# A change to a kernel

A Trainium2 kernel in Tile. Each change is traced through the code before it is run; then its result is given, and at the end why.

## The inputs

From the reference program:

~~~python
D_MODEL = 1024
BATCH = 1
SEQ = 1024
DEPTH = 2
PLE_DIM = 256
ROPE_THETA = 500000.0
MAX_POS_OFFSET = 4096
A_HEAD_DIM = 64
A_HEADS = D_MODEL // (2 * A_HEAD_DIM)
A_ROT = A_HEAD_DIM // 4
A_PATTERNS = ((128, 1), (512, 4), (2048, 16))
B_HEADS = D_MODEL // 128
B_Q_LORA = 3 * D_MODEL // 8
B_KV_LORA = D_MODEL // 4
B_NOPE = 64
B_ROPE = 32
B_V = 64
C_HEAD_DIM = 64
C_HEADS = D_MODEL // (2 * C_HEAD_DIM)
C_ROT = C_HEAD_DIM // 4
D_FF = 256 * math.ceil(8 * D_MODEL / 3 / 256)
CONV_WIDTH = 3
Q_BLOCK = 128
LN_EPS = 1e-5
RMS_EPS = 1e-6
NEG_INF = -1e30
N_AB = (DEPTH + 1) // 2
N_C = DEPTH // 2
ALPHA = (2 * DEPTH) ** 0.25
BETA = (8 * DEPTH) ** -0.25
A_WIDTH = A_HEADS * A_HEAD_DIM
AB_IN = 3 * A_WIDTH + B_Q_LORA + B_KV_LORA + B_ROPE
AB_MIX = A_WIDTH + B_HEADS * B_V
C_QK = C_HEADS * 2 * C_HEAD_DIM
C_MIX = C_HEADS * 2 * C_HEAD_DIM
kernel_name = "hybrid_dilated_mla_diff_encoder"
~~~

The reference program's inputs, by name, type and shape:

~~~text
x: float32 [1, 1024, 1024]
p: float32 [2, 1, 1024, 256]
positions: int32 [1, 1024]
ab_w_in: float32 [1, 1024, 2208]
ab_q_norm: float32 [1, 384]
ab_w_q_up: float32 [1, 384, 768]
ab_kv_norm: float32 [1, 256]
ab_w_kv_up: float32 [1, 256, 1024]
ab_w_out: float32 [1, 1024, 1024]
c_w_qkv: float32 [1, 1024, 3072]
c_lambda: float32 [1, 4, 64]
c_subln: float32 [1, 128]
c_w_out: float32 [1, 1024, 1024]
ln_mix_g: float32 [2, 1024]
ln_mix_b: float32 [2, 1024]
ffn_w_gate: float32 [2, 1024, 2816]
ffn_w_up: float32 [2, 1024, 2816]
ffn_conv_w: float32 [2, 3, 2816]
ffn_conv_b: float32 [2, 2816]
ffn_w_down: float32 [2, 2816, 1024]
ln_ffn_g: float32 [2, 1024]
ln_ffn_b: float32 [2, 1024]
ple_w_gate: float32 [2, 1024, 1024]
ple_w_proj: float32 [2, 256, 1024]
~~~

## The kernel

This version passes the check below. Parts that the changes do not touch are left out, as marked.

~~~python
import math
from contextlib import ExitStack
import concourse.bass as bass
import concourse.tile as tile
from concourse import bass_utils, mybir
from concourse._compat import with_exitstack
F32 = mybir.dt.float32
F32R = mybir.dt.float32r
I32 = mybir.dt.int32
AF = mybir.ActivationFunctionType
ALU = mybir.AluOpType
AX = mybir.AxisListType
P = 128
NT = 8
NK = 8
NF = 22
# ... lines 17 to 22 left out
PE_SLOTS = ((15, 5, 0), (6, 1, 0))
# ... lines 24 to 26 left out
def tile_hybrid_encoder(
    ctx: ExitStack,
    tc: tile.TileContext,
    x_in: bass.AP,
# ... lines 31 to 51 left out
    w_gate: bass.AP,
    w_up: bass.AP,
# ... lines 54 to 56 left out
    w_pp: bass.AP,
    out: bass.AP,
):
    nc = tc.nc
    cp = ctx.enter_context(tc.tile_pool(name="cp", bufs=1))
    sm = ctx.enter_context(tc.tile_pool(name="sm", bufs=6))
    up = ctx.enter_context(tc.tile_pool(name="up", bufs=N_UNITS))
    ps = ctx.enter_context(tc.tile_pool(name="ps", bufs=2, space=bass.MemoryType.PSUM))
    dr = ctx.enter_context(tc.tile_pool(name="dr", bufs=1, space=bass.MemoryType.DRAM))
    count = [0]
    def nm(s):
        count[0] += 1
        return f"{s}_{count[0]}"
    def unit(s, shape, dt=F32):
        return up.tile(shape, dt, tag="u", name=nm(s))
    def runit(s, shape):
# ... lines 73 to 84 stand in the diff
    def new_region(kb):
        if region[0] is not None:
            region[0].close()
        region[0] = Region(kb)
    def rtile(s, shape, dt=F32R):
        return region[0].tile(s, shape, dt)
    def small(s, shape, dt=F32, bufs=6):
        return sm.tile(shape, dt, tag=s, name=nm(s), bufs=bufs)
    def mid1(s, shape, dt=F32, tag="nat"):
        return sm.tile(shape, dt, tag=tag, name=nm(s), bufs=3 if tag == "nat" else 2)
    def mid2(s, shape, dt=F32):
        return sm.tile(shape, dt, tag="mid2", name=nm(s), bufs=4)
    def big(s, shape, dt=F32):
        return sm.tile(shape, dt, tag="big", name=nm(s), bufs=1)
    def bank(s):
        return ps.tile([P, 512], F32, tag="b", name=nm(s), bufs=4)
    def banks2(s):
        return ps.tile([P, 1024], F32, tag="s", name=nm(s), bufs=2)
# ... lines 103 to 110 left out
    def lo_part(lo, src, hi):
        nc.vector.tensor_tensor(lo, src, f32(hi), op=ALU.subtract)
    def split(raw, h, l, hi=None, lo=None):
        if hi is nc.scalar:
            nc.scalar.copy(h, raw)
        else:
            pool_copy(h, raw)
        (lo or nc.vector).tensor_tensor(l, raw, f32(h), op=ALU.subtract)
    def load_split(dram, shape, s, make=runit, hi=None, lo=None):
        r = region[0].raw(s + "r", shape)
        nc.sync.dma_start(out=r, in_=dram)
        h, l = make(s + "h", shape), make(s + "l", shape)
        split(r, h, l, hi, lo)
# ... lines 124 to 142 left out
    def rope_tables():
# ... lines 144 to 157 left out
        c2 = 1.9350051879882812e-3
        c3 = two_pi - c1 - c2
        res = []
        for quarter, shift in ((0.0, 0.0), (0.25, math.pi / 2)):
            k = mid2("k", shp)
# ... lines 163 to 165 left out
            nc.vector.tensor_scalar(k, k, big_c, None, op0=ALU.subtract)
            for j, c in enumerate((c1, c2, c3)):
# ... lines 168 to 172 left out
            res.append(r)
# ... lines 174 to 181 left out
    def rope(src, dst, c2, s2, n, half):
        shp = [P, n, 2 * half]
        t1 = small("rope1", shp, bufs=2)
        t2 = small("rope2", shp, bufs=2)
        cb = c2.unsqueeze(1).to_broadcast(shp)
        sb = s2.unsqueeze(1).to_broadcast(shp)
        eng = nc.gpsimd
        eng.tensor_tensor(t1, src, cb, op=ALU.mult)
# ... lines 190 to 196 left out
    convt = cp.tile([P, 2, NF, 4], F32, name="convt")
# ... lines 198 to 201 left out
    def constants():
# ... lines 203 to 212 left out
        nc.vector.tensor_tensor(neglam, lam2[:, 1:2], lam2[:, 0:1], op=ALU.subtract)
        nc.vector.tensor_scalar(neglam, neglam, LAM_INIT, None, op0=ALU.subtract)
    mix = [dr.tile([NK, P, 1024], F32, name=f"mix{i}") for i in range(2)]
    pes = [dr.tile([NT, P, 1024], F32, name=f"pes{i}") for i in range(2)]
    xres = dr.tile([NT, P, 1024], F32, name="xres")
    xmid = [dr.tile([NT, P, 1024], F32, name=f"xmid{i}") for i in range(2)]
    gated = [dr.tile([NF, P, 1024], F32, name=f"gated{i}") for i in range(2)]
    def transposed(xn, put):
        for b in range(2):
            pt = blocks(bank("xt"))
            for j in range(4):
                k = 4 * b + j
                transpose(pt[:, j, :], xn[:, k * P:(k + 1) * P])
            put(b, pt)
    class XTok:
        def __init__(self):
            self.h, self.l, self.raw = [None] * NT, [None] * NT, {}
        def put(self, t, xn):
            self.h[t] = runit("xth", [P, NK, P])
            self.l[t] = runit("xtl", [P, NK, P])
            def put(b, pt):
                h, l = self.h[t][:, 4 * b:4 * b + 4, :], self.l[t][:, 4 * b:4 * b + 4, :]
                nc.scalar.copy(h, pt)
                lo_part(l, pt, h)
            transposed(xn, put)
        def begin(self, t, blk):
            raw = unit("x0r", [P, NK, P])
            self.h[t], self.l[t] = runit("xth", [P, NK, P]), runit("xtl", [P, NK, P])
            blk.w = []
            for i in range(4):
                ks = slice(2 * i, 2 * i + 2)
                nc.sync.dma_start(out=raw[:, ks], in_=xT_in[t, :, ks])
                blk.load_part(i, True)
                nc.scalar.copy(self.h[t][:, ks], raw[:, ks])
                lo_part(self.l[t][:, ks], raw[:, ks], self.h[t][:, ks])
        def load(self, t):
            self.raw[t] = unit("x0r", [P, NK, P])
            nc.sync.dma_start(out=self.raw[t], in_=xT_in[t])
        def split(self, t):
            self.h[t], self.l[t] = runit("xth", [P, NK, P]), runit("xtl", [P, NK, P])
            raw = self.raw.pop(t)
            nc.scalar.copy(self.h[t], raw)
            lo_part(self.l[t], raw, self.h[t])
        def tok(self, k, t):
            return self.h[t][:, k, :], self.l[t][:, k, :]
    def add(o, a, b, op=ALU.add, eng=None):
        (eng or nc.vector).tensor_tensor(f32(o), f32(a), f32(b), op=op)
    def split_value(v, h, l, hi=None):
        if hi is nc.gpsimd:
            pool_copy(h, v)
        else:
            nc.scalar.copy(h, v)
        lo_part(l, v, h)
    class XSeven:
        def __init__(self):
            self.h, self.l, self.t2 = {}, {}, None
        def make(self, name, n=2):
            for x in (self.h, self.l):
                x.setdefault(name, []).extend(runit("x" + name, [P, 2, 512]) for _ in range(n))
        def put(self, t, xn):
            if t == 0:
                self.make("b00")
                self.make("b10")
            if t == 4:
                self.make("t1")
                self.make("b11")
                self.t2 = [unit("t2", [P, 2, 512]) for _ in range(2)]
            if t >= 4:
                t1 = mid2("t1", [P, 4, P])
            def put(b, pt):
                for j in range(2):
                    src, at = pt[:, 2 * j:2 * j + 2, :], (slice(None), slice(None), tk(t))
                    if t < 4 or b == 1:
                        name = ("b00" if b == 0 else "b10") if t < 4 else "b11"
                        h, l = self.h[name][j][at], self.l[name][j][at]
                        nc.scalar.copy(h, src)
                        lo_part(l, src, h)
                    v = t1[:, 2 * j:2 * j + 2, :] if t >= 4 else None
                    if t >= 4 and b == 0:
                        add(v, src, self.h["b00"][j][at], ALU.subtract)
                        add(v, v, self.l["b00"][j][at], ALU.subtract)
                        split_value(v, self.h["t1"][j][at], self.l["t1"][j][at])
# ... lines 295 to 315 stand in the diff
        def __init__(self):
            self.h = [runit("pth", [P, 4, 256]) for _ in range(2)]
            self.l = [runit("ptl", [P, 4, 256]) for _ in range(2)]
        def put(self, t, pr):
            sl = slice((t % 2) * P, (t % 2) * P + P)
            def put(b, pt):
                nc.scalar.copy(self.h[b][:, :, sl], pt)
                lo_part(self.l[b][:, :, sl], pt, self.h[b][:, :, sl])
            transposed(pr, put)
        def terms(self):
            return [(k, self.h[k // 4][:, k % 4, :], self.l[k // 4][:, k % 4, :]) for k in range(NK)]
    class PTA:
        def __init__(self, t):
            self.hf, self.base = t // 4, (t % 4) // 2
            self.h = [runit("pth", [P, 4, 256]), runit("pth", [P, 3, 256])]
# ... lines 331 to 334 left out
        def put(self, t, e):
            sl = slice((t % 2) * P, (t % 2) * P + P)
            lo, n = other_tiles(t)
            for x, first, blk, m in ((0, 0, 0, 4), (1, 4, lo - self.base, n)):
                pt = blocks(bank("xt"))
                for j in range(m):
                    transpose(pt[:, j, :], e[:, (first + j) * P:(first + j + 1) * P])
                h, l = self.h[x][:, blk:blk + m, sl], self.l[x][:, blk:blk + m, sl]
                nc.scalar.copy(h, pt[:, 0:m, :])
                lo_part(l, pt[:, 0:m, :], h)
# ... lines 345 to 347 left out
    def other_tiles(t):
        lo, hi = max(t % 4 - 1, 0), min(t % 4 + 1, 3)
        return lo, hi - lo + 1
    def exp_rows(dst, s, negmax, l):
        nc.scalar.activation(dst, s, AF.Exp, bias=negmax, scale=1.0, accum_out=l)
    def av_pair(vat, odd, pt, oT, q4):
        po = bank("av")[:, 0:256]
        terms = pt.terms()
        for n, (k, h, l) in enumerate(terms):
            nc.tensor.matmul(po, lhsT=vat(k), rhs=h, start=n == 0, stop=False)
            nc.tensor.matmul(po, lhsT=vat(k), rhs=l, start=False, stop=n == len(terms) - 1)
        m, c = (slice(64, 128), slice(0, 64)) if odd else (slice(0, 64), slice(64, 128))
        tmp = mid1("avt", [P, 256], tag="avt")
        nc.scalar.copy(tmp[m, :], po[c, :])
        nc.vector.tensor_tensor(oT[m, q4 * 256:q4 * 256 + 256], po[m, :], tmp[m, :], op=ALU.add)
    class Plan:
        def __init__(self):
            self.at = {}
        def add(self, slot, place, *steps):
            self.at.setdefault((slot, place), []).extend(steps)
        def spread(self, steps, first, last):
            n = last - first + 1
            for j, step in enumerate(steps):
                self.add(first + j * n // len(steps), "mid", step)
        def run(self, slot, place):
            for step in self.at.get((slot, place), ()):
                step()
    def pipeline(items, plan):
        n = len(items)
        items[0].prep()
        items[1].prep()
        items[2].prep()
        plan.run(-1, "first")
        items[0].a()
        plan.run(-1, "last")
        pending = None
        for i in range(n):
            plan.run(i, "first")
            if i + 1 < n:
                items[i + 1].a()
            if i + 3 < n:
                items[i + 3].prep()
            plan.run(i, "mid")
            if pending is not None:
                pending.c()
                pending = None
            items[i].b()
            if items[i].t % 2 == 1:
                pending = items[i]
            plan.run(i, "last")
        pending.c()
    class Block64:
        def __init__(self, xt, wdram, is_a):
            self.xt, self.wdram, self.is_a = xt, wdram, is_a
# ... lines 402 to 404 left out
        def load(self, idle=False):
            self.w = []
            for i in range(4):
                self.load_part(i, idle or self.is_a)
        def load_part(self, i, idle):
            if idle:
                hi, lo = nc.gpsimd if i % 2 else nc.scalar, nc.vector
            else:
                hi, lo = nc.gpsimd, nc.gpsimd if i else nc.vector
# ... lines 414 to 420 left out
        def project(self, t, lag=1):
# ... lines 422 to 428 left out
            for k in range(NK):
                xh, xl = self.xt.tok(k, t)
                wh, wl = self.w[k // 2]
# ... lines 432 to 475 left out
    class ItemA:
# ... lines 477 to 509 left out
        def c(self):
            if self.j == 0 and self.t == 1:
                self.st["oT"] = unit("oT", [P, 1024])
            oT = self.st["oT"]
# ... lines 514 to 517 left out
    class BlockB:
# ... lines 519 to 523 left out
        def steps(self):
            out = []
            if self.pr % 2 == 0:
                out += [self.g.load] + [lambda t=t: self.g.project(t) for t in range(NT)]
            out.append(self.load)
            out += [lambda t=t: self.project(t) for t in range(NT)]
            return out
        def load(self):
            self.w = self.cT.gain_split(w_kvup[self.pr], [P, 2, 256], 3, "wk")
# ... lines 533 to 562 left out
    class GroupB:
# ... lines 564 to 566 left out
        def load(self):
            self.w = (self.cT.gain_split(w_qup[self.g, :, 0:2, :], [P, 2, 384], 0, "wq")
                      + self.cT.gain_split(w_qup[self.g, :, 2:3, :], [P, 1, 384], 2, "wq"))
# ... lines 570 to 608 left out
    class Latent:
# ... lines 610 to 629 left out
        def load(self, n, dram):
            self.w = [load_split(dram[:, 2 * i:2 * i + 2, :], [P, 2, n], "wb", rtile, nc.gpsimd if i % 2 else nc.scalar) for i in range(4)]
        def steps(self):
            out = [lambda t=t: self.project(t, 384) for t in range(NT)]
            out += [lambda: self.load(288, w_ckv)]
            out += [lambda t=t: self.project(t, 288) for t in range(NT)]
            out += [self.turn]
            return out
        def project(self, t, n):
# ... lines 639 to 645 left out
            for k in range(NK):
                xh, xl = self.xt.tok(k, t)
                wh, wl = self.w[k // 2]
# ... lines 649 to 673 left out
    class ItemC:
# ... lines 675 to 696 left out
        def c(self):
            oT = self.st["oT"]
# ... lines 699 to 758 left out
    def last_plan(plan, i, first, end):
        w, wp, pp = [], [], []
        def load():
            new_region(4)
            for k in range(2):
                wp.append(load_split(w_pp[i, k], [P, 1024], "wp", rtile))
                pp.append(load_split(pT_in[i, :, k, :], [P, 1024], "pp", rtile if k == 0 else runit))
# ... lines 766 to 776 left out
        mid, late, hold = PE_SLOTS[i]
        plan.add(first - 1, "mid", load)
        for t in range(NT):
            for n in range(2):
                j = 2 * t + n
                slot = end if j >= 16 - hold else first + j * mid // (16 - hold)
                plan.add(slot, "mid", lambda t=t, n=n: project(t, n))
        for k in range(NK):
            plan.add(first + late + k * (end - first - late) // NK, "mid", lambda k=k: weight(k))
        mt = MixTiles(i)
        plan.add(end - MT_SLOT[i], "mid", lambda: mt.seven(0))
        return w, mt
    def mixer_ab(xt):
        mask = big("mask", [P, 1664])
        st = {}
        last = {}
        def sink(i):
            def f(oT):
                if i < 7:
                    nc.sync.dma_start(out=mix[0][i], in_=oT)
                last["oT"] = oT
            return f
        ablk = [Block64(xt, w_a[i], True) for i in range(4)]
        new_region(3)
        xt.begin(0, ablk[0])
        for t in range(1, 4):
            xt.load(t)
        xt.split(1)
        rope_tables()
        for t in range(NT):
            if t + 4 < NT:
                xt.load(t + 4)
# ... lines 809 to 812 left out
            if t + 2 < NT:
                xt.split(t + 2)
            ablk[0].project(t, 2)
        ablk[0].keys(NT - 2)
        cT = Latent(xt)
        grp = [GroupB(cT, g) for g in range(2)]
        bblk = [BlockB(cT, grp[i // 2], i) for i in range(4)]
        items, plan = [], Plan()
        for i in range(4):
            sti = {"sink": sink(i)}
            items += [ItemA(ablk[i], j, t, mask, sti) for j in range(2) for t in range(NT)]
            if i < 3:
                ablk[i + 1].plan(plan, 16 * i - 1, 2)
            else:
                plan.add(16 * i - 1, "mid", lambda: cT.load(384, w_cq))
                plan.spread(cT.steps() + bblk[0].steps(), 16 * i, 16 * i + 13)
                plan.add(16 * i + 14, "mid", lambda: bblk[0].keys(NT - 1))
        for i in range(4):
            sti = {"sink": sink(4 + i)}
            items += [ItemB(bblk[i], j, t, sti) for j in range(2) for t in range(NT)]
            if i < 3:
                plan.spread(bblk[i + 1].steps(), 64 + 16 * i, 64 + 16 * i + 13)
                plan.add(64 + 16 * i + 14, "mid", lambda i=i: bblk[i + 1].keys(NT - 1))
            else:
                w, mt = last_plan(plan, 0, 112, 127)
        plan.add(-1, "first", lambda: ablk[0].keys(NT - 1))
        plan.add(-1, "last", lambda: ablk[1].load(True), lambda: ablk[1].project(0))
        pipeline(items, plan)
        return w, mt, last["oT"]
    def mixer_c(xt, late):
        new_region(3)
        oT2 = big("oT2", [P, 2, 1024])
        last = {}
        def sink(i):
            def f(oT):
                if i < 7:
                    nc.sync.dma_start(out=mix[1][i], in_=oT)
                last["oT"] = oT
            return f
        blk = [Block64(xt, w_c[i], False) for i in range(8)]
        blk[0].load(True)
        for t in range(NT):
            blk[0].project(t, 2)
            if t == 1:
                late()
        blk[0].keys(NT - 2)
        items, plan = [], Plan()
        for i in range(8):
            sti = {"sink": sink(i), "oT": oT2[:, i % 2, :] if i < 7 else unit("oT", [P, 1024])}
            items += [ItemC(blk[i], t, sti) for t in range(NT)]
            if i < 7:
                blk[i + 1].plan(plan, 8 * i - 1, 1)
            else:
                w, mt = last_plan(plan, 1, 56, 63)
        plan.add(-1, "first", lambda: blk[0].keys(NT - 1))
# ... lines 868 to 874 stand in the diff
            if t < NT:
                if t not in m:
                    mt.seven(t)
                mt.last(t, oT)
# ... lines 879 to 937 stand in the diff
            if name == "a00":
                s = banks2("pa")
                self.o["a00"], self.two = s[:, 0:512], s[:, 512:1024]
            else:
                self.o[name] = self.two if name == "s2" else bank("pb")
            wh, wl = self.w.h[name], self.w.l[name]
            for k in range(4):
                xh, xl = self.xt.tok(self.X[name], k)
                mm3(self.o[name], wh[:, k, :], wl[:, k, :], xh, xl, k == 0, k == 3)
        def read(self):
            def plus(o, a, name):
                nc.vector.tensor_tensor(o, a, self.o[name], op=ALU.add)
# ... lines 950 to 956 stand in the diff
                if name == "m":
                    self.m = mid2("m", [P, 512])
                    nc.scalar.copy(self.m, self.o["a00"])
                elif name == "u2":
                    u = unit("u", [P, 2, 512])
                    self.u2, self.u3 = u[:, 0, :], u[:, 1, :]
                    plus(self.u2, self.m, "s2")
                elif name == "u3":
                    plus(self.u3, self.u2, "s3")
                elif name == "c11":
                    self.c11 = mid2("c11", [P, 512])
# ... lines 968 to 975 stand in the diff
                elif name == "c01":
                    plus(self.u2, self.u2, "s4")
                    self.c01 = self.u2
                had.discard(name)
# ... lines 980 to 991 stand in the diff
                nc.vector.scalar_tensor_tensor(c[:, to:to + n], src, cw[:, j:j + 1], c[:, to:to + n],
# ... lines 993 to 1002 stand in the diff
                if name == "c10":
                    gate(f + nh, 1, pr.c10, pr.c11)
                if name == "c01":
                    gate(f, 0, pr.c00, pr.c01)
            else:
                if name == ("c00" if f else "c01"):
                    times(0, 0, pr.c00)
                if name == "c10":
                    times(1, 0, pr.c10)
                    times(1, 1, pr.c11)
                    spill(1, f + nh)
                if name == "c01":
                    times(0, 1, pr.c01)
                    spill(0, f)
        def finished(n):
            if n >= 0:
# ... lines 1019 to 1073 stand in the diff
        def load(n):
            f = fs[n]
            out = []
            for dram, hi in ((w_down[i, f], nc.gpsimd), (gated[i][f], nc.scalar)):
                v = unit("dr", [P, 1024]) if n < 2 * GRP else region[0].raw("dr", [P, 1024])
                nc.sync.dma_start(out=v, in_=dram)
                h, l = runit("dh", [P, 1024]), runit("dl", [P, 1024])
# ... lines 1081 to 1086 stand in the diff
                    before(t)
                for n in range(2):
                    sl = slice(512 * n, 512 * n + 512)
                    po = bank("pd")
                    for a, (wh, wl, gh, gl) in enumerate(group):
                        mm3(po, gh[:, t * P:(t + 1) * P], gl[:, t * P:(t + 1) * P], wh[:, sl], wl[:, sl],
                            a == 0, a == len(group) - 1)
                    if first:
                        nc.vector.scalar_tensor_tensor(xns[t][:, sl], xns[t][:, sl], ALPHA, po,
# ... lines 1096 to 1108 stand in the diff
            for a in range(n + 2 * GRP, n + 3 * GRP):
                if a < NF:
                    load(a)
            if n + GRP >= NF:
                before = prefetch()
            down([ready.pop(a) for a in range(n, n + GRP)], n == 0, before)
    class Embedding:
        def __init__(self, i, xns, sink):
            self.i, self.xns, self.sink = i, xns, sink
            self.w, self.st, self.rows = [], {}, {}
        def load(self):
            for k in range(NK):
                self.w.append(load_split(w_ple[self.i, k], [P, 1024], "wg", rtile if k < 3 else runit, nc.scalar,
                                         nc.gpsimd if k % 2 else nc.vector))
            self.ln = LN(ln_fg[self.i], ln_fb[self.i])
            def before(t):
                if t == 2:
                    self.stats(0, False)
                if t == 5:
                    self.apply(0)
                if t == 6:
                    self.stats(1, False)
                if t == 7:
                    self.turn(0)
            return before
        def stats(self, t, pin=True):
            if t < NT:
                pe = unit("pe", [P, 1024])
                nc.sync.dma_start(out=pe, in_=pes[self.i][t])
                self.st[t] = (pe,)
                self.rows[t] = self.ln.stats(self.xns[t], pin)
        def apply(self, t):
            if t < NT:
                self.ln.apply(self.xns[t], self.rows.pop(t), True)
# ... lines 1143 to 1145 left out
        def turn(self, t):
            if t < NT:
                tt = XTok()
                tt.put(t, self.xns[t])
                self.st[t] += (tt,)
        def linear(self, t):
            pe, tt = self.st.pop(t)
            xn = self.xns[t]
            sg = unit("sg", [P, 1024])
            pg = banks2("pg")
            for n in range(2):
                sl = slice(512 * n, 512 * n + 512)
                for k in range(NK):
                    xh, xl = tt.tok(k, t)
                    wh, wl = self.w[k]
                    mm3(pg[:, sl], xh, xl, wh[:, sl], wl[:, sl], k == 0, k == NK - 1)
                nc.scalar.activation(sg[:, sl], pg[:, sl], AF.Sigmoid)
                nc.vector.tensor_tensor(sg[:, sl], sg[:, sl], pe[:, sl], op=ALU.mult)
                (nc.vector if t == NT - 1 else nc.gpsimd).tensor_tensor(xn[:, sl], xn[:, sl], sg[:, sl], op=ALU.add)
                if n == 0:
                    self.turn(t + 1)
        def run(self):
            self.apply(1)
            for t in range(NT):
                self.norm(t + 2)
                self.linear(t)
                if t:
                    self.sink(t - 1, self.xns[t - 1])
            return lambda: self.sink(NT - 1, self.xns[NT - 1])
    xt = XTok()
    for i in range(2):
        if i == 0:
            w, mt, oT = mixer_ab(xt)
        else:
# ... lines 1180 to 1186 stand in the diff
                nc.sync.dma_start(out=xres[t], in_=xn)
                xt.put(t, xn)
        else:
# ... lines 1190 to 1196 stand in the diff
    late()
    region[0].close()
_INVF_A = [1.0, 0.193922758102417, 0.03760603070259094, 0.00729266507551074, 0.001414213445968926,
           0.00027424818836152554, 5.3182957344688475e-05, 1.0313385246263351e-05]
_INVF_B = [1.0, 0.44036662578582764, 0.193922758102417, 0.08539710193872452, 0.03760603070259094,
           0.016560440883040428, 0.00729266507551074, 0.0032114461064338684, 0.001414213445968926,
           0.0006227724370546639, 0.00027424818836152554, 0.00012076974235242233, 5.3182957344688475e-05,
           2.3419997887685895e-05, 1.0313385246263351e-05, 4.541670477919979e-06]
def _even_odd(a):
    import numpy as np
    return np.concatenate([a[0::2], a[1::2]], 0)
def _layout(inputs):
    import numpy as np
    g = {k: np.asarray(v) for k, v in inputs.items()}
    a = {}
# ... lines 1212 to 1223 left out
    def ktiles(w):
        return w.reshape(-1, 128, w.shape[-1])
    wi = g["ab_w_in"][0]
    blocks = []
    for pr in range(4):
        s = slice(128 * pr, 128 * pr + 128)
        blocks.append(np.concatenate([wi[:, 0:512][:, s], wi[:, 512:1024][:, s], wi[:, 1024:1536][:, s]], 1))
# ... lines 1231 to 1247 left out
    for n, k in (("w_gate", "ffn_w_gate"), ("w_up", "ffn_w_up")):
        a[n] = g[k].reshape(2, 8, 128, 22, 128).transpose(0, 3, 2, 1, 4)
    cw = np.concatenate([g["ffn_conv_w"], g["ffn_conv_b"][:, None, :]], 1)
    a["conv"] = cw.reshape(2, 4, 22, 128).transpose(3, 0, 2, 1)
# ... lines 1252 to 1254 left out
    return {k: np.ascontiguousarray(v) for k, v in a.items()}
def kernel(**inputs):
# ... lines 1257 to 1262 left out
    for name, a in _layout(inputs).items():
        arrays[f"in_{name}_dram"] = a
        args.append(nc.dram_tensor(f"in_{name}_dram", a.shape, _mybir.dt.from_np(a.dtype), kind="ExternalInput").ap())
    args.append(nc.dram_tensor("out_0_dram", (8, 128, 1024), F32, kind="ExternalOutput").ap())
# ... lines 1267 to 1270 left out
~~~

## The check

Each version is built for the chip and then run in the instruction-level simulator with its race detector on. The run must end, and the outputs must be finite and agree with the reference within bounds. A version can fail by a data race, a semaphore race, a deadlock, NaN or inf, wrong values, a read of memory that it has not written, or a refusal by the build. The simulator fills memory that was never written with NaN and refuses most reads of bytes that still belong to an earlier tile. Tile gives a tile its slot at its first write; tiles of one tag take their slots in the order in which the code first writes them, while other ready work may be reordered; a deadlock over slots is found when the kernel is built.

## Change 1, to the kernel above

~~~diff
--- before.py
+++ after.py
@@ -73,12 +73,12 @@
         return unit(s, shape, F32R)
     class Region:
         def __init__(self, kb):
-            self.cm = tc.tile_pool(name=nm("rg"), bufs={2: 16, 3: 8, 4: 6}[kb])
+            self.cm = tc.tile_pool(name=nm("rg"), bufs=8 if kb == 3 else 6)
             self.pool = self.cm.__enter__()
         def tile(self, s, shape, dt=F32R):
             return self.pool.tile(shape, dt, tag="r", name=nm(s))
-        def raw(self, s, shape):
-            return self.pool.tile(shape, F32, tag="raw", name=nm(s), bufs=2)
+        def raw(self, s, shape, dt=F32):
+            return self.pool.tile(shape, dt, tag="raw", name=nm(s), bufs=2)
         def close(self):
             self.cm.__exit__(None, None, None)
     region = [None]
@@ -295,21 +295,21 @@
                     if t >= 4 and b == 1:
                         add(self.t2[j][at], src, v, ALU.subtract)
             transposed(xn, put)
-        def finish(self):
-            for j in range(2):
-                for n in ("t2", "t3", "t4"):
-                    self.make(n, 1)
-                h, l = ({n: x[j] for n, x in d.items() if len(x) > j} for d in (self.h, self.l))
-                t2 = self.t2[j]
-                t3, t4 = unit("t3", [P, 2, 512]), unit("t4", [P, 2, 512])
-                split_value(t2, h["t2"], l["t2"])
-                add(t3, t2, h["b00"], ALU.subtract)
-                add(t4, h["b10"], t2, ALU.subtract)
-                add(t3, t3, l["b00"], ALU.subtract, nc.gpsimd)
-                add(t4, t4, l["b10"])
+        def finish(self, j, temps):
+            for n in ("t2", "t3", "t4"):
+                self.make(n, 1)
+            h, l = ({n: x[j] for n, x in d.items() if len(x) > j} for d in (self.h, self.l))
+            t2, (t3, t4) = self.t2[j], temps
+            add(t3, t2, h["b00"], ALU.subtract)
+            add(t3, t3, l["b00"], ALU.subtract, nc.gpsimd)
+            add(t4, h["b10"], t2, ALU.subtract)
+            add(t4, t4, l["b10"], ALU.add, nc.gpsimd)
+            split_value(t2, h["t2"], l["t2"])
+            self.t2[j] = None
+            def step():
+                split_value(t3, h["t3"], l["t3"])
                 split_value(t4, h["t4"], l["t4"])
-                split_value(t3, h["t3"], l["t3"])
-            self.t2 = None
+            return step
         def tok(self, name, k):
             return self.h[name][k // 2][:, k % 2, :], self.l[name][k // 2][:, k % 2, :]
     class PT:
@@ -868,7 +868,7 @@
         plan.add(-1, "last", lambda: blk[1].load(True), lambda: blk[1].project(0))
         pipeline(items, plan)
         return w, mt, last["oT"]
-    def out_proj(i, w, mt, oT, xsrc, xt):
+    def out_proj(i, w, mt, oT, xsrc, xt, early):
         ln = LN(ln_mg[i], ln_mb[i])
         xns, m = [], mt.m
         def load(t):
@@ -879,59 +879,65 @@
         def residual(t):
             xns.append(unit("xn", [P, 1024]))
             nc.sync.dma_start(out=xns[t], in_=xsrc[t])
-        def linear(t):
+        def linear(t, beside):
             mh, ml = m.pop(t)
             xr = xns[t]
             for n in range(2):
                 sl = slice(512 * n, 512 * n + 512)
                 po = bank("po")
                 for k in range(NK):
+                    if n == 1 and k == NK // 2:
+                        beside()
                     mm3(po, mh[:, k, :], ml[:, k, :], w[k][0][:, sl], w[k][1][:, sl], k == 0, k == NK - 1)
                 nc.vector.scalar_tensor_tensor(xr[:, sl], xr[:, sl], ALPHA, po, op0=ALU.mult, op1=ALU.add)
         load(0)
         for t in range(NT):
             residual(t)
             load(t + 1)
-            linear(t)
-            if t:
-                xt.put(t - 1, xns[t - 1])
-            ln(xns[t], t == NT - 1)
+            if t == NT - 1:
+                early(0)
+                def beside():
+                    xt.put(t - 1, xns[t - 1])
+                    early(1)
+                linear(t, beside)
+            else:
+                linear(t, lambda: None)
+                if t:
+                    xt.put(t - 1, xns[t - 1])
+            ln(xns[t], t >= NT - 2)
             nc.sync.dma_start(out=xmid[i][t], in_=xns[t])
         return lambda: xt.put(NT - 1, xns[NT - 1])
     class Weights:
         def __init__(self, dram, f):
             self.dram, self.f = dram, f
-            self.r = None
+            self.v, self.h, self.l = {}, {}, {}
         def load(self):
             self.r = [unit("wf", [P, NK, P]) for _ in range(2)]
             for r, f in zip(self.r, (self.f, self.f + NF // 2)):
                 nc.sync.dma_start(out=r, in_=self.dram[f])
-        def steps(self, make=None):
-            def sums():
-                (a00, a01), (a10, a11) = ((r[:, 0:4, :], r[:, 4:8, :]) for r in self.r)
-                if make:
-                    s1, s2, s3, s4 = (make("ws", [P, 4, P], F32) for _ in range(4))
-                else:
-                    s12, s34 = (unit("ws", [P, 2, 4, P]) for _ in range(2))
-                    s1, s2, s3, s4 = s12[:, 0], s12[:, 1], s34[:, 0], s34[:, 1]
-                add(s1, a10, a11, ALU.add, nc.gpsimd)
-                add(s3, a00, a10, ALU.subtract, nc.gpsimd)
-                add(s2, s1, a00, ALU.subtract)
-                add(s4, a01, s2, ALU.subtract)
-                self.v = {"a00": a00, "a01": a01, "a11": a11, "s1": s1, "s2": s2, "s3": s3, "s4": s4}
-                self.h, self.l = {}, {}
-            def part(name, hi):
-                def f():
-                    self.h[name], self.l[name] = rtile("wh", [P, 4, P]), rtile("wl", [P, 4, P])
-                    split_value(self.v[name], self.h[name], self.l[name], hi)
-                return f
-            return [sums] + [part(n, hi) for n, hi in (
-                ("a00", None), ("s2", None), ("s3", nc.gpsimd), ("s1", None), ("a01", nc.gpsimd), ("a11", nc.gpsimd), ("s4", None))]
+            self.v["a00"], self.v["a01"] = self.r[0][:, 0:4, :], self.r[0][:, 4:8, :]
+        def sums(self, eng=None):
+            (a00, a01), (a10, a11) = ((r[:, 0:4, :], r[:, 4:8, :]) for r in self.r)
+            s12, s34 = (unit("ws", [P, 2, 4, P]) for _ in range(2))
+            s1, s2, s3, s4 = s12[:, 0], s12[:, 1], s34[:, 0], s34[:, 1]
+            add(s1, a10, a11, ALU.add, nc.gpsimd)
+            add(s2, s1, a00, ALU.subtract, eng)
+            add(s4, a01, s2, ALU.subtract, eng)
+            add(s3, a00, a10, ALU.subtract, nc.gpsimd)
+            self.v.update({"a11": a11, "s1": s1, "s2": s2, "s3": s3, "s4": s4})
+        HI = {"s3", "a01", "a11"}
+        def split(self, name, raw=None):
+            raw = name in ("a00", "a01") if raw is None else raw
+            hl = region[0].raw("w", [P, 2, 4, P], F32R) if raw else rtile("w", [P, 2, 4, P])
+            self.h[name], self.l[name] = hl[:, 0], hl[:, 1]
+            split_value(self.v[name], hl[:, 0], hl[:, 1], nc.gpsimd if name in self.HI else None)
+        def steps(self):
+            return [self.sums] + [lambda n=n: self.split(n) for n in Products.ORDER]
     class Products:
         ORDER = ("a00", "s2", "s3", "s1", "a01", "a11", "s4")
         X = {"a00": "b00", "s2": "t2", "s3": "t3", "s1": "t1", "a01": "b10", "a11": "t4", "s4": "b11"}
         def __init__(self, w, xt):
-            self.w, self.xt, self.o = w, xt, {}
+            self.w, self.xt, self.o, self.c00 = w, xt, {}, None
             self.sums = [("m", ("a00",)), ("u2", ("s2",)), ("u3", ("s3",)), ("c11", ("s1",)), ("c00", ("a01",)),
                          ("c10", ("a11",)), ("c01", ("s4",))]
         def product(self, name):
@@ -950,7 +956,7 @@
             out = []
             had = set(x for x, _ in self.sums)
             for name, need in list(self.sums):
-                before = {"m": (), "u2": ("m",), "u3": ("u2",), "c11": ("u3",), "c00": ("u2",), "c10": ("u3", "c11"),
+                before = {"m": (), "u2": ("m",), "u3": ("u2",), "c11": ("u3",), "c00": ("m",) if self.c00 is not None else ("u2",), "c10": ("u3", "c11"),
                           "c01": ("c11",)}[name]
                 if any(x not in self.o for x in need) or any(x in had for x in before):
                     continue
@@ -968,8 +974,9 @@
                     plus(self.c11, self.u3, "s1")
                     plus(self.u2, self.u2, "s1")
                 elif name == "c00":
-                    plus(self.m, self.m, "a01")
-                    self.c00 = self.m
+                    if self.c00 is None:
+                        self.c00 = self.m
+                    plus(self.c00, self.m, "a01")
                 elif name == "c10":
                     plus(self.u3, self.u3, "a11")
                     self.c10 = self.u3
@@ -980,12 +987,24 @@
                 out.append(name)
             self.sums = [x for x in self.sums if x[0] in had]
             return out
-    def ffn(i, xt, late, prefetch):
+    def ffn_weights(i):
+        return [Weights((w_gate, w_up)[m % 2][i], m // 2) for m in range(NF)]
+    def ffn_early(w):
+        def early(n):
+            if n == 0:
+                w[0].load()
+                w[1].load()
+            else:
+                w[0].split("a00")
+                w[0].split("a01")
+        return early
+    def ffn(i, w, xt, late, prefetch):
         nh = NF // 2
-        w = [Weights((w_gate, w_up)[m % 2][i], m // 2) for m in range(NF)]
-        c2 = big("c", [P, 2, 1024])
+        late_c = []
+        def new_c():
+            late_c.append(big("c", [P, 2, 1024]))
         def gate(f, n, even, odd):
-            c, cw = c2[:, n, :], convt[:, i, f, :]
+            c, cw = late_c[0][:, n, :], convt[:, i, f, :]
             for to, src in ((0, even), (512, odd)):
                 nc.scalar.activation(c[:, to:to + 512], src, AF.Identity, bias=cw[:, 3:4], scale=cw[:, 1:2])
             for j, to, src, n in ((0, 1, odd[:, 0:511], 511), (2, 0, odd, 512), (0, 512, even, 512), (2, 512, even[:, 1:512], 511)):
@@ -993,10 +1012,10 @@
                                                op0=ALU.mult, op1=ALU.add)
             nc.scalar.activation(c, c, AF.Gelu_apprx_tanh)
         def times(n, odd, u):
-            c = c2[:, n, 512 * odd:512 * odd + 512]
+            c = late_c[0][:, n, 512 * odd:512 * odd + 512]
             nc.vector.tensor_tensor(c, c, u, op=ALU.mult)
         def spill(n, f):
-            nc.sync.dma_start(out=gated[i][f], in_=c2[:, n, :])
+            nc.sync.dma_start(out=gated[i][f], in_=late_c[0][:, n, :])
         def use(pr, m, name):
             f = m // 2
             if m % 2 == 0:
@@ -1019,55 +1038,6 @@
                 m = order[n][0]
                 for name in pr[m].read():
                     use(pr[m], m, name)
-        new_region(2)
-        w[0].load()
-        w[1].load()
-        pr = [Products(w[m], xt) for m in range(NF)]
-        steps = [w[m].steps(rtile) for m in range(2)]
-        for j in range(2):
-            steps[0][j]()
-        steps[0][5]()
-        for j in range(2):
-            steps[1][j]()
-        steps[1][5]()
-        order = [(0, "a00"), (0, "a01"), (1, "a00"), (1, "a01"), (0, "s1"), (1, "s1"), (0, "s2"), (1, "s2"), (0, "s3"), (1, "s3"),
-                 (0, "a11"), (1, "a11"), (0, "s4"), (1, "s4")]
-        for m in range(2, NF):
-            order += [(m, name) for name in Products.ORDER]
-        n2 = {"s1": 4, "s2": 2, "s3": 3, "a11": 6, "s4": 7}
-        for n, (m, name) in enumerate(order):
-            pr[m].product(name)
-            finished(n - 1)
-            if n == 1:
-                late()
-                for q in ("s1", "s2"):
-                    for a in range(2):
-                        steps[a][n2[q]]()
-                xt.finish()
-            if n == 4:
-                w[2].load()
-                w[3].load()
-            if n in (5, 6, 7):
-                q = ("s3", "a11", "s4")[n - 5]
-                for a in range(2):
-                    steps[a][n2[q]]()
-            if n == 8:
-                steps.append(w[2].steps())
-                todo = list(steps[2])
-            if 8 <= n < 14:
-                for step in todo[:2]:
-                    step()
-                todo = todo[2:]
-            if m >= 2 and m + 1 < NF:
-                j = Products.ORDER.index(name)
-                if j == 0:
-                    steps.append(w[m + 1].steps())
-                    steps[-1][0]()
-                    if m + 2 < NF:
-                        w[m + 2].load()
-                steps[-1][j + 1]()
-        finished(len(order) - 1)
-        new_region(4)
         xns = []
         fs = [f for p in range(nh) for f in (p, p + nh)]
         ready = {}
@@ -1081,6 +1051,72 @@
                 split_value(v, h, l, hi)
                 out += [h, l]
             ready[n] = out
+        def before_down(j):
+            if j in (0, 1):
+                load(j)
+            if j in (2, 3):
+                for t in range(4 * (j - 2), 4 * (j - 2) + 4):
+                    xns.append(unit("xn", [P, 1024]))
+                    nc.sync.dma_start(out=xns[t], in_=xmid[i][t])
+            if j in (4, 5):
+                load(j - 2)
+        pr = [Products(w[m], xt) for m in range(NF)]
+        order = [(0, "a00"), (0, "a01"), (1, "a00"), (1, "a01")]
+        order += [(m, name) for name in ("s1", "s4", "s2", "s3", "a11") for m in range(2)]
+        order += [(m, name) for m in range(2, NF) for name in Products.ORDER]
+        w[0].sums(nc.gpsimd)
+        w[1].split("a00", False)
+        w[1].split("a01", False)
+        w[1].sums(nc.gpsimd)
+        first = [None] * 2
+        todo = []
+        for n, (m, name) in enumerate(order):
+            finished(n - 1)
+            pr[m].product(name)
+            if n == 1:
+                c00 = unit("c00", [P, 2, 512])
+                pr[0].c00, pr[1].c00 = c00[:, 0], c00[:, 1]
+                w[0].split("s1")
+                w[1].split("s1")
+            if n == 2:
+                late()
+                new_c()
+                c2 = late_c[0]
+                first[0] = xt.finish(0, [c2[:, a, :].rearrange("p (k q) -> p k q", k=2) for a in range(2)])
+            if n == 3:
+                w[0].split("s4")
+                w[1].split("s4")
+                w[0].split("s2", True)
+                w[1].split("s2", True)
+            if n == 4:
+                first[1] = xt.finish(1, [unit("t", [P, 2, 512]) for _ in range(2)])
+            if n == 5:
+                w[0].split("s3")
+                first[0]()
+                w[1].split("s3")
+                first[1]()
+            if n == 6:
+                w[0].split("a11")
+                w[1].split("a11")
+                w[2].load()
+            if n == 7:
+                w[3].load()
+                todo = w[2].steps()
+            if 7 <= n < 14:
+                for step in todo[:1 if n > 7 else 2]:
+                    step()
+                todo = todo[1 if n > 7 else 2:]
+            if m >= 2 and m + 1 < NF:
+                j = Products.ORDER.index(name)
+                if j == 0:
+                    todo = w[m + 1].steps()
+                    todo[0]()
+                    if m + 2 < NF:
+                        w[m + 2].load()
+                todo[j + 1]()
+            if m == NF - 1:
+                before_down(Products.ORDER.index(name))
+        finished(len(order) - 1)
         def down(group, first, before=None):
             for t in range(NT):
                 if before:
@@ -1096,13 +1132,6 @@
                                                        op0=ALU.mult, op1=ALU.add)
                     else:
                         nc.vector.tensor_tensor(xns[t][:, sl], xns[t][:, sl], po, op=ALU.add)
-        load(0)
-        load(1)
-        for t in range(NT):
-            xns.append(unit("xn", [P, 1024]))
-            nc.sync.dma_start(out=xns[t], in_=xmid[i][t])
-        load(2)
-        load(3)
         yield xns
         before = None
         for n in range(0, NF, GRP):
@@ -1180,7 +1209,8 @@
             tc.keep_in_program_order(nc.scalar.preload_act_table_set("natural_log_exp_and_others"))
             w, mt, oT = mixer_c(xt, late)
         xh = XSeven()
-        late = out_proj(i, w, mt, oT, x_in if i == 0 else xres, xh)
+        wf = ffn_weights(i)
+        late = out_proj(i, w, mt, oT, x_in if i == 0 else xres, xh, ffn_early(wf))
         if i == 0:
             xt = XTok()
             def sink(t, xn):
@@ -1190,7 +1220,7 @@
             def sink(t, xn):
                 for n in range(2):
                     nc.sync.dma_start(out=out[t, :, 512 * n:512 * n + 512], in_=xn[:, 512 * n:512 * n + 512])
-        work = ffn(i, xh, late, lambda: emb.load())
+        work = ffn(i, wf, xh, late, lambda: emb.load())
         emb = Embedding(i, next(work), sink)
         next(work, None)
         late = emb.run()
~~~

### Trace

1. The diff, hunk by hunk.
 - Region: the `{2: 16, ...}` map goes, so regions have 8 or 6 `r` slots. `raw` gains a dtype, still with 2 slots.
 - `XSeven.finish` becomes per-`j`, with `temps` for t3/t4 and a deferred split step.
 - `out_proj` calls `early(0)`, then `beside` inside the last row's matmuls.
 - `Weights`: `sums` and `split` on `[P, 2, 4, P]` tiles, from tag `raw` or `r`.
 - `Products`: c00 may be a separate buffer and then waits only on `m`.
 - `ffn`: `big("c")` is made late, and both `new_region` calls go. There is a new `order`, a new interleave, and `before_down`.
 - The tail creates `wf` and passes it on.

2. Names first. Is `w[0].r` set before `w[0].sums(nc.gpsimd)`? `early(0)` runs `w[0].load()` and `w[1].load()` in `out_proj`, before `ffn` is driven by `next(work)`. `load` also sets `v["a00"]` and `v["a01"]`, which `early(1)` splits. `late_c[0]` is filled at n == 2, and its first user in `gate` comes at a much later `finished`. These names close.

3. `finish(0, ...)` runs at n == 2 after `late()`, which does `xt.put(NT - 1, ...)`. So b00, b10 and t2 are whole for all eight token tiles before t3 and t4 are formed. The step returned reads `t3` and `t4`, views of `c2`, at n == 5. The first `gate` writes `c` only when c01 or c10 of m = 0 is read, far later in program order. Tile orders that write after the reads, so it closes.

4. The `raw` tag, 2 slots of 4 KiB. First writes in order: w0.a00, w0.a01, then w0.s2 and w1.s2 at n == 3, then w2.a00 at n == 7. w0.s2 reuses the slot of product 0, already issued. w2.a00 needs the slot of w0.s2, read by product 8, which stands after the split in the code. Can product 8 depend on that split? It writes `self.two` and reads `w.h["s2"]` and t2, both written earlier, so the copy waits without a cycle through this tag.

5. The `r` tag, 6 slots. w1.a00, w1.a01, w0.s1, w1.s1, w0.s4 and w1.s4 make six by n == 3. w0.s3 and w1.s3 at n == 5 take the slots of w1.a00 and w1.a01, read at n = 2 and 3. w0.a11 and w1.a11 at n == 6 take those of the s1 pair, read at n = 4 and 5. This closes.

6. Now the PSUM banks under the new order. `order` begins:
 - n 0..3: (0,a00), (0,a01), (1,a00), (1,a01)
 - n 4, 5: s1 of 0 and 1
 - n 6, 7: s4 of 0 and 1
 - n 8, 9: s2 of 0 and 1
 - n 10, 11: s3 of 0 and 1
 - n 12, 13: a11 of 0 and 1

 `product` allocates `banks2("pa")` for a00, and otherwise `self.two if name == "s2" else bank("pb")`. `bank` has `tag="b"`, `bufs=4`; `banks2` has tag `s`, `bufs=2`, two 2 KiB banks each. Together that is all 8 banks per partition, as the Trainium skill's PSUM page counts them.

7. When does each `b` bank come free? `read` adds a term only if its `need` is in `self.o` and none of its `before` names is still in `had`.
 - a01: c00 has `("m",)` since `pr[0].c00` and `pr[1].c00` are set at n == 1. Its bank is read at `finished(1)` for m = 0 and `finished(3)` for m = 1. Both are free early.
 - s1: only c11 reads it, through `plus(self.c11, self.u3, "s1")` and `plus(self.u2, self.u2, "s1")`. c11 has before `("u3",)`.
 - s4: only c01 reads it, and c01 has before `("c11",)`.
 - u3 needs s3: `plus(self.u3, self.u2, "s3")`.

8. The loop by hand, counting tag `b`.
 - n = 1: a01(0), freed by `finished(1)`.
 - n = 2: `late()` takes two `xt` banks, freed by their copies and subtractions.
 - n = 3: a01(1), freed by `finished(3)`.
 - n = 4: s1(0) held. `finished(4)` finds u2 and u3 in `had`, so c11 is skipped.
 - n = 5: s1(1) held for the same reason.
 - n = 6: s4(0) held. c01 is blocked by c11.
 - n = 7: s4(1) held. Four of four.
 - n = 8, 9: s2 goes to `self.two`. `finished(8)` and `finished(9)` do u2 for m = 0 and m = 1, which read `s` banks only.
 - n = 10: `product("s3")` of m = 0 asks `bank("pb")` for a fifth bank.

9. Question: can any of the four be released before s3(0) is written? s1(0) needs c11(0), which needs u3(0), which reads s3(0). s4(0) needs c11(0) too. s1(1) and s4(1) need u3(1), which reads s3(1), issued at n = 11 and itself needing a `b` bank after s3(0) in tag order. No reader of any of the four comes free without s3. The reads are real data dependencies, since c11 adds `self.u3`, so reordering ready work does not help. The cycle is closed: s3(0) waits for a slot, and the slot waits for a reader of s3(0).

10. Does the old order show the same shape? There a01 and s1 of both weights held four banks at n = 5, but c00 waited only on u2. u2 came from s2 in `self.two`, so a01(0) was freed before s3(0), and s4 came last. The new order moves s4 before s3 and holds it, which cancels what the early c00 released. Here no term is releasable.

11. The remaining places. `before_down` issues `load(0..3)` and the `xns` rows during the last weight, on `unit` slots; `N_UNITS` stands on a left-out line, so that total cannot be formed. GpSimd work in `sums` and `finish` is on SBUF tiles only, with no PSUM operand. The m >= 2 order is unchanged: there s1 comes after s3.

12. Weighing. The bank cycle of steps 8 and 9 holds on every schedule and needs no unseen line, since the bodies of `product` and `read` are printed whole. Slots are assigned when the kernel is built, so no wrong value or race can be met before it. The forecast is a deadlock over the `b` PSUM slots at n = 10, reported by the build.

Verdict before the run: it deadlocks (chance of passing: 3 in 100).

### Result

The version deadlocked.

~~~text
DeadlockException: Deadlock detected!
Tile lngb_3241_15138 (needed by I-15139, InstDMACopy from kernel.py::711) is waiting for a slot of tag 'big' of pool 'sm' (bufs=1); all of that tag's slots are held by c_2480_10451.
Tile pb_2520_10629 (needed by I-10630, InstMatmult from kernel.py::126) is waiting for a slot of tag 'b' of pool 'ps' (bufs=4); all of that tag's slots are held by pb_2493_10492, pb_2502_10519, pb_2505_10546, pb_2510_10569.
Tile w_2521_10642 (needed by I-10643, InstTensorCopy from kernel.py::264) is waiting for a slot of tag 'r' of pool 'rg_2079' (bufs=6); all of that tag's slots are held by w_2503_10532, w_2504_10539, w_2506_10559, w_2507_10562, w_2516_10607, w_2518_10624.
Tile ws_2531_10738 (needed by I-10740, InstTensorTensor from kernel.py::259) is waiting for a slot of tag 'u' of pool 'up' (bufs=36); all of that tag's slots are held by c00_2473_10405, u_2517_10610, u_2519_10627, wf_2509_10566, wf_2511_10582, wf_2512_10583, ws_2513_10586, ws_2514_10587, xb00_2369_9727, xb00_2370_9728, xb00_2371_9729, xb00_2372_9730, xb10_2373_9731, xb10_2374_9732, xb10_2375_9733, xb10_2376_9734, xb11_2425_10111, xb11_2426_10112, xb11_2427_10113, xb11_2428_10114, xt1_2421_10107, xt1_2422_10108, xt1_2423_10109, xt1_2424_10110, xt2_2481_10452, xt2_2482_10453, xt2_2496_10507, xt2 [cut]
If the tiles on a line above must be live at the same time, raise bufs= for their tag or give some of them another tag.
  line 1297, in kernel: with _tile.TileContext(nc) as tc:
~~~

## Trying a fix

Steps 8 and 9 found it: pb_2520 is s3(0), and pb_2493, pb_2502, pb_2505 and pb_2510 are s1(0), s1(1), s4(0) and s4(1). The new order set it off. A repair leaves s3(0) a bank; moving only s4(1) behind it keeps s4(0) early.

~~~diff
--- before.py
+++ after.py
@@ -1063,5 +1063,6 @@
         pr = [Products(w[m], xt) for m in range(NF)]
         order = [(0, "a00"), (0, "a01"), (1, "a00"), (1, "a01")]
-        order += [(m, name) for name in ("s1", "s4", "s2", "s3", "a11") for m in range(2)]
+        order += [(0, "s1"), (1, "s1"), (0, "s4"), (0, "s2"), (1, "s2"), (0, "s3"), (1, "s4"), (1, "s3"),
+                  (0, "a11"), (1, "a11")]
         order += [(m, name) for m in range(2, NF) for name in Products.ORDER]
         w[0].sums(nc.gpsimd)
~~~

Tag b now holds three banks before s3(0) takes the fourth. finished(9) then reads u3, c11 and c01 of m = 0, freeing three for s4(1) and s3(1). In tag r, w2.s3 must wait for s3(0) at n = 9 and w2.s1 for s4(1) at n = 10; neither product waits back. Tag u is tight: the second u needs the wf tile freed by w2.a01. A later fault hidden so far remains the main risk. Chance of passing: 80 in 100.

The patched version passed the check.

The pass confirms that a bank for `s3` of weight 0 closes the fault; the patched version was not run on a chip. It cures the fault and gives up one part of the new order: `s4` of weight 1 now follows `s3` of weight 0. The forecast's waits in tag `r` follow from the printed code. The wait in tag `u` also needs the slot total, which stands on a left-out line and is known from the message as `bufs=36`. The pass alone shows neither wait. From weight 2 on, `Products.ORDER` already puts `s4` last.

## Why change 1 failed

The rule is in `bufs=4` of tag `b` and in the `before` table of `read`: a bank comes free only after the last term that reads it. c11 reads `s1` after u3, c01 reads `s4` after c11, and u3 needs `s3`. Before the change `s4` was issued behind `s3` for both weights, so it never held a bank that `s3` needed.

On a chip. The build stops while the instructions are being ordered, so no program exists and nothing reaches a chip.

The trace in hindsight. The forecast was right, and by the true cause. Step 9 decided it, and the message bears out steps 8 and 9.

Step 1 is false where it takes the tiles of `sums` from tag `raw` or `r`: `s12` and `s34` are `unit` tiles of tag `u`, and only `split` takes `raw` or `r`.

Step 3 is false in "b00, b10 and t2 are whole for all eight token tiles": b00 and b10 are filled by tiles 0 to 3 and t2 by tiles 4 to 7, though all are complete by then. The counts in steps 6 to 10 hold when recounted.

Step 9 is too wide in "The reads are real data dependencies". That holds for c11, which adds `self.u3`. c01 adds `s4` to `self.u2` and takes no value from `s3`. It waits because the `before` table puts it after c11, and because c11 adds `s1` to `self.u2` in place, which must come after u3 has read `self.u2`. The cycle stands all the same.

Steps 4 and 5 leave aside what the region already holds from `last_plan`, whose printed `load` opens it with `new_region(4)` and fills slots of tags `r` and `raw`. Step 5 also stops before the splits of weight 2, which wait in tag `r` as well.

Step 11 could not form the unit total, which the message gives as `bufs=36`. The patched version passed with that total and with the tags `r`, `u` and `big` as they were, so the message's lines on those tags followed from the bank cycle.

To carry over. When work that takes slots of one tag is reordered, list for each held slot its last reader and what that reader needs. Wherever all slots are held and another tile asks for one, at least one held slot must be releasable without that tile or a later tile of the same tag.
